# A change to a kernel

A Trainium2 kernel in Tile for eight cores. Each change is traced through the code before it is run; then its result is given, and at the end why.

## The inputs

From the reference program:

~~~python
D_MODEL = 2048
BATCH = 1
SEQ = 512
DEPTH = 1
DEC_BATCH = 1
DEC_SEQ = 256
PAST_LEN = 128
MIX_WIDTH = D_MODEL
ATTN_HEAD_DIM = 128
ATTN_WIDTH = MIX_WIDTH // 2
ATTN_HEADS = ATTN_WIDTH // ATTN_HEAD_DIM
DILATED_PATTERNS = ((128, 1), (512, 4), (2048, 16))
ATTN_BLOCK = 64
DN_KEY_DIM = 128
DN_VAL_DIM = 128
DN_VAL_WIDTH = MIX_WIDTH - ATTN_WIDTH
DN_HEADS = DN_VAL_WIDTH // DN_VAL_DIM
DN_KEY_WIDTH = DN_HEADS * DN_KEY_DIM
DN_CONV_CH = 2 * DN_KEY_WIDTH + DN_VAL_WIDTH
CONV_WIDTH = 5
CHUNK = 64
N_DIR = 2
PROJ_SIZES = (ATTN_WIDTH, ATTN_WIDTH, ATTN_WIDTH, ATTN_WIDTH,
              DN_KEY_WIDTH, DN_KEY_WIDTH, DN_VAL_WIDTH, DN_VAL_WIDTH,
              N_DIR * DN_HEADS, N_DIR * DN_HEADS)
PROJ_WIDTH = sum(PROJ_SIZES)
NORM_EPS = 1e-6
NEG_BIG = -1e30
kernel_name = 'hybrid_dilated_attn_gated_deltanet_encoder'
_drawn_inputs = setup_float32
def setup_float32(seed: int = 0) -> dict:
    key = jax.random.key(0)
    ks = jax.random.split(key, 11)
    f32 = jnp.float32
    x_prompt = jax.random.normal(ks[0], (BATCH, SEQ, D_MODEL), f32)
    x_sample = jax.random.normal(ks[1], (DEC_BATCH, DEC_SEQ, D_MODEL), f32)
    norm_in_gain = 1.0 + 0.02 * jax.random.normal(ks[2], (DEPTH, D_MODEL), f32)
    w_in = jax.random.normal(ks[3], (DEPTH, D_MODEL, PROJ_WIDTH), f32) * (D_MODEL ** -0.5)
    conv_w = jax.random.normal(ks[4], (DEPTH, CONV_WIDTH, DN_CONV_CH), f32) * (CONV_WIDTH ** -0.5)
    a_log = jnp.log(jax.random.uniform(ks[5], (DEPTH, N_DIR, DN_HEADS), f32, minval=1.0, maxval=16.0))
    dt = jnp.exp(jax.random.uniform(ks[6], (DEPTH, N_DIR, DN_HEADS), f32,
                                    minval=float(np.log(1e-3)), maxval=float(np.log(1e-1))))
    dt_bias = dt + jnp.log(-jnp.expm1(-dt))
    delta_norm_gain = 1.0 + 0.02 * jax.random.normal(ks[7], (DEPTH, DN_VAL_DIM), f32)
    w_out = jax.random.normal(ks[8], (DEPTH, MIX_WIDTH, D_MODEL), f32) * (MIX_WIDTH ** -0.5)
    final_norm_gain = 1.0 + 0.02 * jax.random.normal(ks[9], (D_MODEL,), f32)
    return {'x_prompt': x_prompt, 'x_sample': x_sample, 'norm_in_gain': norm_in_gain, 'w_in': w_in,
            'conv_w': conv_w, 'a_log': a_log, 'dt_bias': dt_bias, 'delta_norm_gain': delta_norm_gain,
            'w_out': w_out, 'final_norm_gain': final_norm_gain}
def setup_float32(seed=0):
    import zlib
    import numpy as np
    out = dict(_drawn_inputs(seed))
    spreads = {}
    factors = {'norm_in_gain': 4.217, 'delta_norm_gain': 6.963, 'final_norm_gain': 2.786}
    for name, (base, spread) in spreads.items():
        noise = np.random.default_rng([zlib.crc32(name.encode()), seed]).standard_normal(out[name].shape)
        drawn = base * np.exp(spread * noise) if base else spread * noise
        out[name] = jnp.asarray(drawn.astype(out[name].dtype))
    for name, factor in factors.items():
        out[name] = (out[name] * factor).astype(out[name].dtype)
    return out
def setup_inputs():
    return {k: jnp.asarray(v).astype(jnp.bfloat16) for k, v in setup_float32(0).items()}
~~~

## The kernel

This version passes the check below. Parts that the changes do not touch are left out, as marked.

~~~python
import math
import numpy as np
import concourse.bass as bass
from concourse import mybir
BF = mybir.dt.bfloat16
F32 = mybir.dt.float32
ALU = mybir.AluOpType
ACT = mybir.ActivationFunctionType
D = 2048
KT = 16
NT = 6
NINST = 12
BIG = 1e30
def input_shard_spec():
    return {}
def _np_bf16(a):
    import ml_dtypes
    return np.ascontiguousarray(a).astype(ml_dtypes.bfloat16)
def _bias_strips():
    p = np.arange(128)[:, None]
    f = np.arange(896)[None, :]
    d = np.abs(f - 384 - p)
    c = (d <= 64).astype(np.float64) + ((d % 4 == 0) & (d <= 256)) + ((d % 16 == 0) & (d <= 1024))
    strips = []
    for h in range(8):
        slope = 2.0 ** (-(h + 1))
        v = np.where(c > 0, -slope * d + np.log(np.maximum(c, 1)), -BIG) * math.sqrt(128.0)
        strips.append(v)
    return np.stack(strips).astype(np.float32)
def _merge_masks():
    p = np.arange(128)[:, None]
    f = np.arange(128)[None, :]
    out = np.zeros((2, 7, 128, 128))
    for li, b in enumerate([1, 2, 4, 8, 16, 32, 64]):
        same = (p // (2 * b)) == (f // (2 * b))
        plow = (p // b) % 2
        flow = (f // b) % 2
        out[0, li] = same & (plow == 1) & (flow == 0)
        out[1, li] = same & (plow == 0) & (flow == 1)
    return out
def kernel(tc, ins, outs):
    nc = tc.nc
    pid = nc.partition_id()
    V, S, G, PE = nc.vector, nc.scalar, nc.gpsimd, nc.tensor
    p = np.arange(128)[:, None]
    f = np.arange(128)[None, :]
    strips_d = nc.inline_tensor(_bias_strips(), name="c_strips")
    f32c = np.zeros((128, 2, 128), np.float32)
# ... lines 49 to 51 left out
    mm = _merge_masks()
    bfc = np.zeros((128, 7, 128))
    bfc[:, 0] = p == f
    bfc[:, 1] = 1.0
    bfc[:, 2] = p <= f
    bfc[:, 3] = p >= f
    bfc[:, 4] = (p // 32) == (f // 32)
    bfc[:, 5] = mm[1, 5]
    bfc[:, 6] = mm[0, 5]
    bfc_d = nc.inline_tensor(_np_bf16(bfc), name="c_bf")
    ident_d = nc.inline_tensor(_np_bf16(np.eye(128)), name="c_id")
    cmp_c = np.zeros((128, 11, 32))
    cmp_c[:, 0] = (p % 32) == f[:, :32]
    for d in range(2):
        for li in range(5):
            full = mm[d, li]
            for q in range(4):
                blk = full[q * 32:(q + 1) * 32, q * 32:(q + 1) * 32]
                cmp_c[q * 32:(q + 1) * 32, 1 + d * 5 + li] = blk.T if li == 0 else -blk
    cmp_d = nc.inline_tensor(_np_bf16(cmp_c), name="c_cmp")
    x_p, x_s, w_in, conv_w = ins["x_prompt"], ins["x_sample"], ins["w_in"], ins["conv_w"]
    w_out = ins["w_out"]
    def xrows(t):
        return x_p[0, t * 128:(t + 1) * 128, :] if t < 4 else x_s[0, (t - 4) * 128:(t - 3) * 128, :]
    ctx = []
    def pool(**kw):
        cm = tc.tile_pool(**kw)
        ctx.append(cm)
        return cm.__enter__()
    C = pool(name="const", bufs=1)
    X = pool(name="xw", bufs=1)
    R3 = pool(name="rot", bufs=6)
    psA = pool(name="psA", bufs=4, space=bass.MemoryType.PSUM)
    psB = pool(name="psB", bufs=4, space=bass.MemoryType.PSUM)
    def bank(dtype=F32, pl=None):
        pl = pl or psB
        n = 512 if dtype == F32 else 1024
        return pl.tile([128, n], dtype, name="bk")
    wblk = {}
    G_AQ, G_AK, G_AV, G_AG, G_DQ, G_DK, G_DV, G_DG = range(8)
    SLOT = {G_AV: 4096, G_DG: 8192, G_AG: 12288, G_AQ: 16384, G_AK: 20480, G_DK: 24576, G_DQ: 28672, G_DV: 32768}
    def load_w(g):
        w = X.tile([128, KT, 128], BF, name=f"w{g}", offset=SLOT[g])
        nc.sync.dma_start(out=w[:], in_=w_in[0, :, bass.ds(pid * 128 + g * 1024, 128)].rearrange("(k p) c -> p k c", p=128))
        wblk[g] = w
    xraw = X.tile([128, KT, 768], BF, name="xraw", offset=0)
    PAIRS = ((512, x_s, 0), (0, x_p, 0), (256, x_p, 256))
    def load_xT(pi, kh):
        lo, src, r0 = PAIRS[pi]
        nc.sync.dma_start_transpose(out=xraw[:, kh * 8:(kh + 1) * 8, lo:lo + 256],
                                    in_=src[0, r0:r0 + 256, kh * 1024:(kh + 1) * 1024])
    idt = C.tile([128, 128], BF, name="idt")
    nc.sync.dma_start(out=idt[:], in_=ident_d[:, :])
    ident = idt[:]
    rows_t = C.tile([32, 128], BF, name="rows")
    nc.sync.dma_start(out=rows_t[0:16, :], in_=ins["norm_in_gain"][0, :].rearrange("(k c) -> k c", c=128))
    load_w(G_DK)
    load_xT(0, 0)
    load_xT(0, 1)
    load_xT(1, 0)
    load_xT(1, 1)
    load_xT(2, 0)
    load_xT(2, 1)
    for g in range(3):
        nc.sync.dma_start(out=rows_t[16 + g * 5:21 + g * 5, :], in_=conv_w[0, :, bass.ds(pid * 128 + g * 1024, 128)])
    nc.sync.dma_start(out=rows_t[31:32, :], in_=ins["delta_norm_gain"][:, :])
    wab = C.tile([128, KT, 32], BF, name="wab")
    nc.sync.dma_start(out=wab[:], in_=w_in[0, :, 8192:8224].rearrange("(k p) c -> p k c", p=128))
    al_t = C.tile([128, 2, 8], BF, name="al")
    nc.sync.dma_start(out=al_t[:], in_=ins["a_log"][0:1, :, :].broadcast_to([128, 2, 8]))
    dt_t = C.tile([128, 2, 8], BF, name="dt")
    nc.sync.dma_start(out=dt_t[:], in_=ins["dt_bias"][0:1, :, :].broadcast_to([128, 2, 8]))
    load_w(G_DQ)
    bfc_t = C.tile([128, 7, 128], BF, name="bfc")
    nc.sync.dma_start(out=bfc_t[:], in_=bfc_d[:, :, :])
    f32c_t = C.tile([128, 2, 128], F32, name="f32c")
    nc.sync.dma_start(out=f32c_t[:], in_=f32c_d[:, :, :])
    cmp_t = C.tile([128, 11, 32], BF, name="cmp")
    nc.sync.dma_start(out=cmp_t[:], in_=cmp_d[:, :, :])
    load_w(G_DV)
    for g in (G_AQ, G_AK, G_AV):
        load_w(g)
    strip = C.tile([128, 896], F32, name="strip")
    nc.sync.dma_start(out=strip[:], in_=strips_d[bass.ds(pid, 1), :, :].rearrange("o p f -> p (o f)"))
    for g in (G_AG, G_DG):
        load_w(g)
    xres = C.tile([128, NT, 256], BF, name="xres")
    nc.sync.dma_start(out=xres[:, 0:4, :], in_=x_p[0, :, bass.ds(pid * 256, 256)].rearrange("(t p) c -> p t c", p=128))
    nc.sync.dma_start(out=xres[:, 4:6, :], in_=x_s[0, :, bass.ds(pid * 256, 256)].rearrange("(t p) c -> p t c", p=128))
    fgain = C.tile([128, 256], BF, name="fgain")
    nc.sync.dma_start(out=fgain[:], in_=ins["final_norm_gain"][bass.ds(pid * 256, 256)].unsqueeze(0).broadcast_to([128, 256]))
    wo = X.tile([128, KT, 256], BF, name="wo", offset=0)
    nc.sync.dma_start(out=wo[:], in_=w_out[0, :, bass.ds(pid * 256, 256)].rearrange("(k p) c -> p k c", p=128))
    pw = C.tile([128, 1], F32, name="pw")
    G.memset(pw[:], -0.5)
    ones_t = C.tile([128, 1], BF, name="ones_t")
    G.memset(ones_t[:], 1.0)
    Ze = C.tile([128, NINST, 128], BF, name="Ze")
    Xe = C.tile([128, NINST, 128], BF, name="Xe")
    Ye = C.tile([128, NINST, 128], BF, name="Ye")
    G.memset(Ze[:], 0.0)
    G.memset(Xe[:], 0.0)
    G.memset(Ye[:], 0.0)
    def rsqrt_cols(out, in_, n):
        G.tensor_tensor(out, in_, pw[:].broadcast_to([128, n]), op=ALU.pow)
    def flat(ap):
        return ap.rearrange("p a b -> p (a b)")
    def hilo(col, n):
        hl = R3.tile([128, 2, n], BF, name=f"hl{n}")
        V.tensor_copy(hl[:, 0, :], col)
        V.tensor_tensor(hl[:, 1, :], col, hl[:, 0, :], op=ALU.subtract)
        return hl
    def row_bcast(ps, col, n):
        hl = hilo(col, n)
        for i in range(n):
            for h in range(2):
                PE.matmul(ps[:, i * 128:(i + 1) * 128], lhsT=hl[:, h, i:i + 1].broadcast_to([128, 128]), rhs=ident,
                          start=(h == 0), stop=(h == 1))
    last_act = {}
    def act_after(inst, *keys):
        for k in keys:
            for prev in last_act.get(k, []):
                tc.add_manual_dep(inst.ins, prev.ins.name,
                                  mybir.DependencyInfo(mybir.DependencyClass.NoSync, mybir.DependencyReason.DATA),
                                  reason="table order")
        return inst
    def act_mark(key, inst):
        last_act.setdefault(key, []).append(inst)
        return inst
    rstd = C.tile([128, NT], F32, name="rstd")
    rowb = C.tile([128, 768], F32, name="rowb")
    xT = C.tile([128, KT, 768], BF, name="xT", tag="big")
    cols = C.tile([128, 32], F32, name="cols")
    bkc = bank(BF)
    PE.transpose(bkc[:, 0:16], rows_t[0:16, :], ident[0:16, 0:16])
    V.tensor_copy(cols[:, 0:16], bkc[:, 0:16])
    def prep_pair(pi):
        lo = PAIRS[pi][0]
        t0 = lo // 128
        bs = bank(F32, psA)
        for kh in range(2):
            sq = R3.tile([128, 8, 256], BF, name="sqx", tag="r4")
            S.activation(sq[:], xraw[:, kh * 8:(kh + 1) * 8, lo:lo + 256], ACT.Square)
            for k in range(kh * 8, kh * 8 + 8):
                V.tensor_scalar(xT[:, k, lo:lo + 256], xraw[:, k, lo:lo + 256], cols[:, k:k + 1], None, op0=ALU.mult)
            for ti in range(2):
                for k in range(8):
                    PE.matmul(bs[:, kh * 2 + ti:kh * 2 + ti + 1], lhsT=sq[:, k, ti * 128:(ti + 1) * 128], rhs=ones_t[:],
                              start=(k == 0), stop=(k == 7))
        ms = R3.tile([128, 4], F32, name="ms")
        V.tensor_scalar(ms[:], bs[:, 0:4], 1.0 / D, 0.5e-6, op0=ALU.mult, op1=ALU.add)
        V.tensor_tensor(ms[:, 0:2], ms[:, 0:2], ms[:, 2:4], op=ALU.add)
        rsqrt_cols(rstd[:, t0:t0 + 2], ms[:, 0:2], 2)
        br = bank(F32, psA)
        row_bcast(br, rstd[:, t0:t0 + 2], 2)
        S.copy(rowb[:, lo:lo + 256], br[:, 0:256])
    WIDE = ((512, 256), (0, 512))
    def project(g, evac, order=WIDE):
        for lo, n in order:
            b = bank(F32, psA)
            for k in range(KT):
                PE.matmul(b[:, 0:n], lhsT=wblk[g][:, k, :], rhs=xT[:, k, lo:lo + n], start=(k == 0), stop=(k == KT - 1))
            evac(b[:, 0:n], lo, n)
    PADW = 512 + 4 + 256 + 4
    conv2 = {}
    cin = {}
    def conv_proj(gi, g, order=WIDE):
        buf = C.tile([128, PADW], BF, name=f"cin{gi}")
        cin[gi] = buf
        G.memset(buf[:, 0:2], 0.0)
        G.memset(buf[:, 514:518], 0.0)
        G.memset(buf[:, 774:776], 0.0)
        def ev(ps, lo, n):
            off = 518 if lo == 512 else 2 + lo
            V.tensor_tensor(buf[:, off:off + n], ps, rowb[:, lo:lo + n], op=ALU.mult)
        for o in order:
            project(g, ev, (o,))
            yield
    def conv_act(gi, lo, n, *after):
        if gi not in conv2:
            conv2[gi] = C.tile([128, 768], BF, name=f"cv{gi}")
        o, buf = conv2[gi], cin[gi]
        off = 0 if lo == 0 else 516
        b = bank()
        for tap in range(5):
            PE.matmul(b[:, 0:n], lhsT=diag[:, gi * 5 + tap, :], rhs=buf[:, off + tap:off + tap + n],
                      start=(tap == 0), stop=(tap == 4))
        th = R3.tile([128, 512], F32, name="th", tag="r4")
        act_mark(f"tanh{gi}", act_after(S.activation(th[:, 0:n], b[:, 0:n], ACT.Tanh, scale=0.5), *after))
        V.scalar_tensor_tensor(o[:, lo:lo + n], th[:, 0:n], 1.0, b[:, 0:n], op0=ALU.add, op1=ALU.mult)
    wsel = C.tile([128, KT, 4], BF, name="wsel")
    ab = C.tile([128, NT, 4], F32, name="ab")
    babs = bank(F32, psB)
    def ab_pair(t0):
        for t in (t0, t0 + 1):
            for k in range(KT):
                PE.matmul(babs[:, t * 4:(t + 1) * 4], lhsT=xT[:, k, t * 128:(t + 1) * 128], rhs=wsel[:, k, :],
                          start=(k == 0), stop=(k == KT - 1))
    kproj = conv_proj(1, G_DK, ((512, 256), (0, 256), (256, 256)))
    prep_pair(0)
    next(kproj)
    prep_pair(1)
    next(kproj)
    prep_pair(2)
    next(kproj)
    bkc2 = bank(BF)
    PE.transpose(bkc2[:, 0:32], rows_t[:, :], ident[0:32, 0:32])
    V.tensor_copy(cols[:, 16:32], bkc2[:, 16:32])
    dngain = C.tile([128, 1], F32, name="dngain")
    V.tensor_scalar(dngain[:], cols[:, 31:32], 0.5, None, op0=ALU.mult)
    diag = C.tile([128, 15, 128], BF, name="diag", tag="d4")
    for j in (5, 6, 7, 8, 9):
        V.tensor_scalar(diag[:, j, :], ident, cols[:, 16 + j:17 + j], None, op0=ALU.mult)
    for j in (0, 1, 2, 3, 4, 10, 11, 12, 13, 14):
        G.tensor_scalar(diag[:, j, :], ident, cols[:, 16 + j:17 + j], None, op0=ALU.mult)
    V.tensor_copy(wsel[:], wab[:, :, bass.ds(pid, 25)][:, :, 0:25:8])
    ab_pair(4)
    ab_pair(0)
    ab_pair(2)
    V.tensor_tensor(ab[:], babs[:, 0:NT * 4].rearrange("p (t c) -> p t c", c=4),
                    rstd[:].unsqueeze(2).broadcast_to([128, NT, 4]), op=ALU.mult)
    abv = ab[:].rearrange("p t c -> p c t")
    z = C.tile([128, 2, NT], F32, name="z")
    alc = C.tile([128, 2], F32, name="alc")
    V.tensor_copy(alc[:], al_t[:, :, bass.ds(pid, 1)].rearrange("p a b -> p (a b)"))
    dtc = C.tile([128, 2], F32, name="dtc")
    V.tensor_copy(dtc[:], dt_t[:, :, bass.ds(pid, 1)].rearrange("p a b -> p (a b)"))
    V.tensor_tensor(z[:], abv[:, 2:4, :], dtc[:].unsqueeze(2).broadcast_to([128, 2, NT]), op=ALU.add)
    nz = C.tile([128, 2, NT], F32, name="nz")
    V.tensor_scalar(nz[:], z[:], -1.0, None, op0=ALU.mult)
    V.tensor_tensor(nz[:], nz[:], z[:], op=ALU.min)
    S.activation(nz[:], nz[:], ACT.Exp)
    act_mark("preln", S.activation(alc[:], alc[:], ACT.Exp))
    beta = C.tile([128, 2, NT], F32, name="beta")
    act_mark("preln", S.activation(beta[:], abv[:, 0:2, :], ACT.Exp, scale=-1.0))
    act_mark("ln", act_after(S.activation(nz[:], nz[:], ACT.Ln, bias=1.0), "preln"))
    V.scalar_tensor_tensor(z[:], z[:], 0.0, nz[:], op0=ALU.max, op1=ALU.add)
    V.tensor_scalar(alc[:], alc[:], -1.0, None, op0=ALU.mult)
    gg = C.tile([128, 2, NT], F32, name="gg")
    V.tensor_tensor(gg[:], z[:], alc[:].unsqueeze(2).broadcast_to([128, 2, NT]), op=ALU.mult)
    ghl = C.tile([128, 2, 2, NT], BF, name="ghl")
    V.tensor_copy(ghl[:, 0], gg[:])
    V.tensor_tensor(ghl[:, 1], gg[:], ghl[:, 0], op=ALU.subtract)
    V.tensor_scalar(beta[:], beta[:], 1.0, None, op0=ALU.add)
    V.reciprocal(beta[:], beta[:])
    hbeta = C.tile([128, 2, NT], F32, name="hbeta")
    V.tensor_scalar(hbeta[:], beta[:], 0.5, None, op0=ALU.mult)
    knT = C.tile([128, 768], BF, name="knT")
    for lo, n in WIDE:
        nt, t0 = n // 128, lo // 128
        conv_act(1, lo, n, "ln")
        sqk = R3.tile([128, 512], BF, name="sqk", tag="r2")
        S.activation(sqk[:, 0:n], conv2[1][:, lo:lo + n], ACT.Square)
        bq = bank()
        for i in range(nt):
            PE.matmul(bq[:, i:i + 1], lhsT=sqk[:, i * 128:(i + 1) * 128], rhs=ones_t[:], start=True, stop=True)
        kn = R3.tile([128, 4], F32, name="kn")
        V.tensor_scalar(kn[:, 0:nt], bq[:, 0:nt], 4e-6, None, op0=ALU.add)
        kr = R3.tile([128, 4], F32, name="kr")
        rsqrt_cols(kr[:, 0:nt], kn[:, 0:nt], nt)
        br = bank()
        row_bcast(br, kr[:, 0:nt], nt)
        V.tensor_tensor(knT[:, lo:lo + n], conv2[1][:, lo:lo + n], br[:, 0:n], op=ALU.mult)
    gccol = C.tile([128, 2, NT], F32, name="gccol")
    gcrow = C.tile([128, 2, NT, 128], F32, name="gcrow")
    for d in range(2):
        lm = bfc_t[:, 2 + d, :]
        b = bank()
        for h in range(2):
            PE.matmul(b[:, 0:NT], lhsT=lm, rhs=ghl[:, h, d, :], start=(h == 0), stop=(h == 1))
        V.tensor_copy(gccol[:, d, :], b[:, 0:NT])
        for t0, n in ((4, 2), (0, 4)):
            b = bank()
            for i in range(n):
                for h in range(2):
                    PE.matmul(b[:, i * 128:(i + 1) * 128], lhsT=ghl[:, h, d, t0 + i:t0 + i + 1].broadcast_to([128, 128]),
                              rhs=lm, start=(h == 0), stop=(h == 1))
            S.copy(gcrow[:, d, t0:t0 + n, :].rearrange("p a b -> p (a b)"), b[:, 0:n * 128])
    ET = C.tile([128, 2, NT, 128], BF, name="ET", tag="et3")
    for d in range(2):
        ex = R3.tile([128, NT, 128], F32, name="ex", tag="r4")
        for t in range(NT):
            V.scalar_tensor_tensor(ex[:, t, :], gcrow[:, d, t, :], gccol[:, d, t:t + 1], f32c_t[:, d, :],
                                   op0=ALU.subtract, op1=ALU.add)
        act_after(S.activation(ET[:, d], ex[:], ACT.Exp), "ln")
    M = C.tile([128, 2, NT, 128], BF, name="M", tag="a3")
    for t0, n in ((4, 2), (0, 4)):
# ... lines 339 to 348 left out
    Mb = C.tile([128, NINST, 128], BF, name="Mb", tag="mbu")
    V.tensor_tensor(Mb[:], Mv, bfc_t[:, 4:5, :].broadcast_to([128, NINST, 128]), op=ALU.mult)
    M32 = C.tile([128, NINST, 128], BF, name="M32", tag="m32")
# ... lines 352 to 354 left out
    egc = C.tile([128, 2, NT], F32, name="egc")
    act_after(S.activation(egc[:], gccol[:], ACT.Exp), "ln")
    gl = C.tile([128, 2, NT], F32, name="gl")
    V.tensor_copy(gl[:, 0, :], gcrow[:, 0, :, 127])
    V.tensor_copy(gl[:, 1, :], gcrow[:, 1, :, 0])
    kdec = C.tile([128, 2, NT], F32, name="kdec")
    V.tensor_tensor(kdec[:], gl[:], gccol[:], op=ALU.subtract)
    act_after(S.activation(kdec[:], kdec[:], ACT.Exp), "ln")
    egl = C.tile([128, 2, NT], F32, name="egl")
    act_after(S.activation(egl[:], gl[:], ACT.Exp), "ln")
    def q32(q):
        return slice(q * 32, (q + 1) * 32)
    def vtrans(dst, src):
        V.transpose(flat(dst[:]), flat(src[:]))
    def expand(dst, src, plan):
        for q, ds_, on_act in plan:
            (S.copy if on_act else V.tensor_copy)(dst[q32(q), ds_, q32(q)], src[q32(q), ds_, :])
    ALLI = slice(0, NINST)
    FULLPLAN = ((0, ALLI, False), (1, ALLI, True), (2, ALLI, False), (3, ALLI, False))
    mc = C.tile([128, NINST, 32], BF, name="mc")
    for q in range(4):
        ps = q32(q)
        V.tensor_tensor(mc[ps].rearrange("p (d t) f -> p d t f", d=2), M[ps, :, :, q32(q)],
                        cmp_t[ps, 1:11:5, :].unsqueeze(2).broadcast_to([32, 2, 6, 32]), op=ALU.mult)
    Zc = C.tile([128, NINST, 32], BF, name="Zc0")
    Xc = C.tile([128, NINST, 32], BF, name="Xc0")
# ... lines 381 to 383 left out
    for li in range(1, 5):
# ... lines 385 to 387 left out
        Yc = R3.tile([128, NINST, 32], BF, name="Yc", tag="r2")
# ... lines 389 to 394 left out
        Xn = C.tile([128, NINST, 32], BF, name=f"Xc{li}")
        S.copy(flat(Xn[:]), b2[:, 0:384])
        Xc = Xn
        Zc = C.tile([128, NINST, 32], BF, name=f"Zc{li}")
        vtrans(Zc, Xc)
        expand(Ze, Zc, FULLPLAN)
    DI = (slice(0, 6), slice(6, 12))
# ... lines 402 to 407 left out
    Yc = R3.tile([128, NINST, 32], BF, name="Yc", tag="r2")
    V.tensor_copy(flat(Yc[:]), b[:, 0:384])
    for d in range(2):
        for j, (hi, lo) in enumerate(HI32[d]):
# ... lines 412 to 421 left out
        hi, lo = HI32[d][d]
        V.tensor_scalar(Xe[q32(hi), DI[d], q32(lo)], b2v[q32(hi), DI[d], :], -1.0, None, op0=ALU.mult)
    for d in range(2):
        for j, (hi, lo) in enumerate(HI32[d]):
# ... lines 426 to 432 left out
        lo, hi = H64[d], H64[1 - d]
# ... lines 434 to 440 left out
        src = b2[lo, 0:384].rearrange("p (i f) -> p i f", f=64)
# ... lines 442 to 447 left out
    for _ in conv_proj(2, G_DV):
        pass
    for _ in conv_proj(0, G_DQ):
        pass
    ktok = C.tile([128, NT, 128], BF, name="ktok")
    dvtok = C.tile([128, NT, 128], BF, name="dvtok")
    def to_tok(src, dst):
        b = bank(BF)
        for t in range(NT):
            PE.transpose(b[:, t * 128:(t + 1) * 128], src[:, t * 128:(t + 1) * 128], ident)
        S.copy(dst[:].rearrange("p a b -> p (a b)"), b[:, 0:768])
    to_tok(knT, ktok)
    runs = ((0, 5, 1), (1, 4, 1), (0, 1, 3), (1, 0, 3))
    def inst(d, t):
        return d * 6 + t
    kg = C.tile([128, NINST, 128], BF, name="kg")
    Kd = C.tile([128, NINST, 128], BF, name="Kd")
    for d, t0, n in runs:
# ... lines 466 to 470 left out
    for lo, n in WIDE:
        conv_act(2, lo, n, "ln")
    to_tok(conv2[2], dvtok)
    for lo, n in WIDE:
        conv_act(0, lo, n, "ln")
    q2 = conv2[0]
    sqq = C.tile([128, 768], BF, name="sqq")
    S.activation(sqq[:], q2[:], ACT.Square, scale=0.128)
    qrow = C.tile([128, 2, NT, 128], BF, name="qrow", tag="q3")
    act_after(S.activation(qrow[:], gcrow[:], ACT.Exp), "ln")
    qe = C.tile([128, 2, 768], BF, name="qe")
    for d in range(2):
        V.tensor_tensor(qe[:, d, :], q2[:], qrow[:, d].rearrange("p a b -> p (a b)"), op=ALU.mult)
    inT = C.tile([128, 2, NT, 128], BF, name="inT")
    for t0, n in ((4, 2), (0, 4)):
# ... lines 486 to 492 left out
    U = C.tile([128, NINST, 128], BF, name="U", tag="mbu")
    W = C.tile([128, NINST, 128], BF, name="W", tag="m32")
    for i0, n in groups:
        d, t0 = i0 // 6, i0 % 6
# ... lines 497 to 501 left out
    for d, t0, n in runs:
# ... lines 503 to 507 left out
    MT = C.tile([128, NINST, 128], BF, name="MT", tag="x64")
# ... lines 509 to 515 left out
    for d, seq in ((0, (4, 5)), (1, (5, 4)), (0, (0, 1, 2, 3)), (1, (3, 2, 1, 0))):
        prev = None
        for n, t in enumerate(seq[:-1]):
# ... lines 519 to 523 left out
            st = C.tile([128, 128], BF, name=f"St{d}_{seq[n + 1]}")
# ... lines 525 to 527 left out
    QeT = C.tile([128, NINST, 128], BF, name="QeT", tag="et3")
    for d, t0, n in runs:
# ... lines 530 to 533 left out
    oT = C.tile([128, 768], F32, name="oT", tag="oT")
    orow = C.tile([128, 768], F32, name="orow", tag="orow")
    for tiles, base, slen in (((4, 5), 512, 256), ((0, 1, 2, 3), 0, 512)):
        nt = len(tiles)
        b = bank()
        for n, t in enumerate(tiles):
            o = b[:, n * 128:(n + 1) * 128]
            ops = []
            for d in range(2):
                i = inst(d, t)
                ops.append((U[:, i, :], inT[:, d, t, :]))
                if (d, t) in St:
                    ops.append((St[(d, t)][:], QeT[:, i, :]))
            for m, (l_, r_) in enumerate(ops):
                PE.matmul(o, lhsT=l_, rhs=r_, start=(m == 0), stop=(m == len(ops) - 1))
        sq = R3.tile([128, 512], BF, name="osq", tag="r2")
        S.activation(sq[:, 0:slen], b[:, 0:slen], ACT.Square)
        V.tensor_scalar(oT[:, base:base + slen], b[:, 0:slen], dngain[:], None, op0=ALU.mult)
        b2 = bank()
        for n, t in enumerate(tiles):
            PE.matmul(b2[:, n:n + 1], lhsT=sq[:, n * 128:(n + 1) * 128], rhs=ones_t[:], start=True, stop=False)
            PE.matmul(b2[:, n:n + 1], lhsT=sqq[:, t * 128:(t + 1) * 128], rhs=ones_t[:], start=False, stop=True)
        om = R3.tile([128, 4], F32, name="om")
        V.tensor_scalar(om[:, 0:nt], b2[:, 0:nt], 1.0 / 128, 128 * 4e-12, op0=ALU.mult, op1=ALU.add)
        orr = R3.tile([128, 4], F32, name="orr")
        rsqrt_cols(orr[:, 0:nt], om[:, 0:nt], nt)
        br = bank()
        row_bcast(br, orr[:, 0:nt], nt)
        V.tensor_tensor(orow[:, base:base + slen], oT[:, base:base + slen], br[:, 0:slen], op=ALU.mult)
    aqT = C.tile([128, 768], BF, name="aqT")
    akT = C.tile([128, 768], BF, name="akT")
    sdg = C.tile([128, 768], BF, name="sdg")
    sag = C.tile([128, 768], BF, name="sag")
    mixA = C.tile([128, 768], BF, name="mixA")
    mixD = C.tile([128, 768], BF, name="mixD")
    def row_ev(dst):
        return lambda ps, lo, n: V.tensor_tensor(dst[:, lo:lo + n], ps, rowb[:, lo:lo + n], op=ALU.mult)
    project(G_AK, row_ev(akT))
    project(G_AQ, row_ev(aqT))
    vtok = C.tile([128, NT, 128], BF, name="vtok")
    for t0, n in ((4, 2), (0, 4)):
        b = bank(F32, psA)
        for i in range(n):
            for k in range(KT):
                PE.matmul(b[:, i * 128:(i + 1) * 128], lhsT=xT[:, k, (t0 + i) * 128:(t0 + i + 1) * 128], rhs=wblk[G_AV][:, k, :],
                          start=(k == 0), stop=(k == KT - 1))
        for i in range(n):
            S.activation(vtok[:, t0 + i, :], b[:, i * 128:(i + 1) * 128], ACT.Copy, scale=rstd[:, t0 + i:t0 + i + 1])
    PTs = {}
    def softmax(tiles, base, slen):
        nk = slen // 128
        PT = C.tile([128, nk, slen], BF, name=f"PT{base}", tag=("d4" if base == 0 else "PT1"))
        PTs[base] = PT
        for qi, t in enumerate(tiles):
            b = bank()
            PE.matmul(b[:, 0:slen], lhsT=aqT[:, t * 128:(t + 1) * 128], rhs=akT[:, base:base + slen], start=True, stop=True)
            s = R3.tile([128, 512], F32, name="s", tag="r4")
            mx = R3.tile([128, 1], F32, name="mx")
            off = 384 - 128 * qi
            V.tensor_tensor_reduce(out=s[:, 0:slen], in0=b[:, 0:slen], in1=strip[:, off:off + slen], op0=ALU.add, op1=ALU.max,
                                   scale=128.0 ** -0.5, scalar=-3e38, accum_out=mx[:])
            V.tensor_scalar(mx[:], mx[:], -1.0, None, op0=ALU.mult)
            pr = R3.tile([128, 512], BF, name="pr", tag="r2")
            l = R3.tile([128, 1], F32, name="l")
            act_after(S.activation(pr[:, 0:slen], s[:, 0:slen], ACT.Exp, bias=mx[:], accum_out=l[:]), "ln")
            V.reciprocal(l[:], l[:])
            V.tensor_scalar(pr[:, 0:slen], pr[:, 0:slen], l[:], 0.5, op0=ALU.mult, op1=ALU.mult)
            b = bank(BF)
            for kt in range(nk):
                PE.transpose(b[:, kt * 128:(kt + 1) * 128], pr[:, kt * 128:(kt + 1) * 128], ident)
            S.copy(PT[:, :, qi * 128:(qi + 1) * 128], b[:, 0:slen].rearrange("p (a b) -> p a b", b=128))
    def gate_ev(dst):
        def ev(ps, lo, n):
            gp = R3.tile([128, 512], F32, name="gp", tag="r4")
            V.tensor_tensor(gp[:, 0:n], ps, rowb[:, lo:lo + n], op=ALU.mult)
            th = R3.tile([128, 512], F32, name="th", tag="r4")
            act_after(S.activation(th[:, 0:n], gp[:, 0:n], ACT.Tanh, scale=0.5), "ln")
            V.scalar_tensor_tensor(dst[:, lo:lo + n], th[:, 0:n], 1.0, gp[:, 0:n], op0=ALU.add, op1=ALU.mult)
        return ev
    SEQS = (((4, 5), 512, 256), ((0, 1, 2, 3), 0, 512))
    for sq_ in SEQS:
        softmax(*sq_)
    project(G_AG, gate_ev(sag))
    for tiles, base, slen in SEQS:
        nk = slen // 128
        b = bank()
        for kt in range(nk):
            PE.matmul(b[:, 0:slen], lhsT=vtok[:, tiles[kt], :], rhs=PTs[base][:, kt, :], start=(kt == 0), stop=(kt == nk - 1))
        V.tensor_tensor(mixA[:, base:base + slen], b[:, 0:slen], sag[:, base:base + slen], op=ALU.mult)
    project(G_DG, gate_ev(sdg))
    for _, base, slen in SEQS:
        V.tensor_tensor(mixD[:, base:base + slen], orow[:, base:base + slen], sdg[:, base:base + slen], op=ALU.mult)
    allA = X.tile([128, 8, 768], BF, name="allA", offset=24576)
    allDp = X.tile([128, 8, 512], BF, name="allDp", offset=8192)
    allDs = X.tile([128, 8, 256], BF, name="allDs", offset=16384)
    PW = 2 * 256 + 4
    pieces = ((4, 5), (0, 1), (2, 3))
    ybig = C.tile([128, 3, 8, PW], BF, name="ybig", tag="big")
    yall = [ybig[:, i] for i in range(3)]
    ysend = [C.tile([128, PW], BF, name=f"ysend{i}") for i in range(3)]
    yssq = C.tile([128, NT], F32, name="yssq")
    grp = [list(range(8))]
    with tc.collective(replica_groups=grp, shared_outs=[allA[:], allDp[:], allDs[:]] + yall, sems=6) as cc:
        def bcast(j, dst, src):
            inc = cc.remote_dma_broadcast_einops(dst, src, remote_sem=cc.sems[j], repeat="R p f -> S p R f")
            cc.wait_inc(cc.sems[j], inc, acquire=[dst])
        bcast(0, allA[:], mixA[:])
        bcast(1, allDs[:], mixD[:, 512:768])
        bcast(2, allDp[:], mixD[:, 0:512])
        for pi, tiles in enumerate(pieces):
            for ti, t in enumerate(tiles):
                b = bank()
                for k in range(16):
                    if k < 8:
                        l_ = allA[:, k, t * 128:(t + 1) * 128]
                    elif t >= 4:
                        l_ = allDs[:, k - 8, (t - 4) * 128:(t - 3) * 128]
                    else:
                        l_ = allDp[:, k - 8, t * 128:(t + 1) * 128]
                    PE.matmul(b[:, 0:256], lhsT=l_, rhs=wo[:, k, :], start=(k == 0), stop=(k == 15))
                y = R3.tile([128, 256], F32, name="y", tag="r2")
                V.tensor_tensor(y[:], b[:, 0:256], xres[:, t, :], op=ALU.add)
                jk = R3.tile([128, 256], BF, name="jk", tag="r2")
                S.activation(jk[:], y[:], ACT.Square, accum_out=yssq[:, t:t + 1])
                V.tensor_tensor(ysend[pi][:, ti * 256:(ti + 1) * 256], y[:], fgain[:], op=ALU.mult)
                V.tensor_copy(ysend[pi][:, 512 + ti:513 + ti], yssq[:, t:t + 1])
                V.tensor_tensor(ysend[pi][:, 514 + ti:515 + ti], yssq[:, t:t + 1], ysend[pi][:, 512 + ti:513 + ti], op=ALU.subtract)
            bcast(3 + pi, yall[pi], ysend[pi][:])
    for pi, tiles in enumerate(pieces):
        ya = yall[pi]
        tot = R3.tile([128, 2], F32, name="tot")
        V.tensor_reduce(tot[:], ya[:, :, 512:516].rearrange("p r (h t) -> p t h r", t=2), axis=mybir.AxisListType.XY, op=ALU.add)
        V.tensor_scalar(tot[:], tot[:], 1.0 / D, 1e-6, op0=ALU.mult, op1=ALU.add)
        rf = R3.tile([128, 2], F32, name="rf")
        rsqrt_cols(rf[:], tot[:], 2)
        for ti, t in enumerate(tiles):
            yo = R3.tile([128, 8, 256], BF, name="yo", tag="r4")
            V.tensor_scalar(yo[:], ya[:, :, ti * 256:(ti + 1) * 256], rf[:, ti:ti + 1], None, op0=ALU.mult)
            dst = outs[0][0, t * 128:(t + 1) * 128, :] if t < 4 else outs[1][0, (t - 4) * 128:(t - 3) * 128, :]
            nc.sync.dma_start(out=dst, in_=yo[:].rearrange("p a b -> p (a b)"))
    for cm in reversed(ctx):
        cm.__exit__(None, None, None)
~~~

## The check

Each version is built for the chip and then run in the instruction-level simulator with its race detector on. The run must end, and the outputs must be finite and agree with the reference within bounds. A version can fail by a data race, a semaphore race, a deadlock, NaN or inf, wrong values, a read of memory that it has not written, or a refusal by the build. The simulator fills memory that was never written with NaN and refuses most reads of bytes that still belong to an earlier tile. Tile gives a tile its slot at its first write; tiles of one tag take their slots in the order in which the code first writes them, while other ready work may be reordered; a deadlock over slots is found when the kernel is built. The race detector takes semaphore waits and drains, with what follows from them, as order. Queue order serves between TensorE's matmuls and transposes, except in the row-tile case below; on another engine it does not order a compute instruction's write after an earlier compute instruction's read, whatever the distance. It also counts as data races, when nothing orders them, two engines on one PSUM bank and 32-partition quadrant, reads included; two matmuls from different row tiles of one tiling mode into one bank and quadrant; and two Pool instructions in which different Q7 cores both read or both write the same 16 partitions, the cores being counted from each operand's start partition. A wait on an engine's compute instruction covers its earlier compute instructions. Most reads of SBUF or PSUM bytes last written under another tensor's name are refused, padding included.

## Change 1, to the kernel above

~~~diff
--- before.py
+++ after.py
@@ -81,55 +81,54 @@
     C = pool(name="const", bufs=1)
     X = pool(name="xw", bufs=1)
     R3 = pool(name="rot", bufs=6)
-    psA = pool(name="psA", bufs=4, space=bass.MemoryType.PSUM)
-    psB = pool(name="psB", bufs=4, space=bass.MemoryType.PSUM)
+    psA = pool(name="psA", bufs=3, space=bass.MemoryType.PSUM)
+    psB = pool(name="psB", bufs=3, space=bass.MemoryType.PSUM)
+    psC = pool(name="psC", bufs=2, space=bass.MemoryType.PSUM)
     def bank(dtype=F32, pl=None):
         pl = pl or psB
         n = 512 if dtype == F32 else 1024
         return pl.tile([128, n], dtype, name="bk")
     wblk = {}
     G_AQ, G_AK, G_AV, G_AG, G_DQ, G_DK, G_DV, G_DG = range(8)
-    SLOT = {G_AV: 4096, G_DG: 8192, G_AG: 12288, G_AQ: 16384, G_AK: 20480, G_DK: 24576, G_DQ: 28672, G_DV: 32768}
+    SLOT = {G_DG: 0, G_AG: 4096, G_DK: 8192, G_DQ: 12288, G_DV: 16384, G_AK: 20480, G_AQ: 24576, G_AV: 28672}
     def load_w(g):
         w = X.tile([128, KT, 128], BF, name=f"w{g}", offset=SLOT[g])
         nc.sync.dma_start(out=w[:], in_=w_in[0, :, bass.ds(pid * 128 + g * 1024, 128)].rearrange("(k p) c -> p k c", p=128))
         wblk[g] = w
-    xraw = X.tile([128, KT, 768], BF, name="xraw", offset=0)
+    def gain_w(g, eng):
+        eng.tensor_tensor(wblk[g][:], wblk[g][:], gcols.unsqueeze(2).broadcast_to([128, KT, 128]), op=ALU.mult)
+    xT = C.tile([128, KT, 768], BF, name="xT", tag="big")
     PAIRS = ((512, x_s, 0), (0, x_p, 0), (256, x_p, 256))
-    def load_xT(pi, kh):
+    def load_xT(pi):
         lo, src, r0 = PAIRS[pi]
-        nc.sync.dma_start_transpose(out=xraw[:, kh * 8:(kh + 1) * 8, lo:lo + 256],
-                                    in_=src[0, r0:r0 + 256, kh * 1024:(kh + 1) * 1024])
+        nc.sync.dma_start_transpose(out=xT[:, :, lo:lo + 256], in_=src[0, r0:r0 + 256, :])
     idt = C.tile([128, 128], BF, name="idt")
     nc.sync.dma_start(out=idt[:], in_=ident_d[:, :])
     ident = idt[:]
     rows_t = C.tile([32, 128], BF, name="rows")
     nc.sync.dma_start(out=rows_t[0:16, :], in_=ins["norm_in_gain"][0, :].rearrange("(k c) -> k c", c=128))
+    load_xT(0)
     load_w(G_DK)
-    load_xT(0, 0)
-    load_xT(0, 1)
-    load_xT(1, 0)
-    load_xT(1, 1)
-    load_xT(2, 0)
-    load_xT(2, 1)
+    load_xT(1)
+    wab = C.tile([128, KT, 32], BF, name="wab")
+    nc.sync.dma_start(out=wab[:], in_=w_in[0, :, 8192:8224].rearrange("(k p) c -> p k c", p=128))
+    load_xT(2)
     for g in range(3):
         nc.sync.dma_start(out=rows_t[16 + g * 5:21 + g * 5, :], in_=conv_w[0, :, bass.ds(pid * 128 + g * 1024, 128)])
     nc.sync.dma_start(out=rows_t[31:32, :], in_=ins["delta_norm_gain"][:, :])
-    wab = C.tile([128, KT, 32], BF, name="wab")
-    nc.sync.dma_start(out=wab[:], in_=w_in[0, :, 8192:8224].rearrange("(k p) c -> p k c", p=128))
+    load_w(G_DQ)
+    bfc_t = C.tile([128, 7, 128], BF, name="bfc")
+    nc.sync.dma_start(out=bfc_t[:], in_=bfc_d[:, :, :])
     al_t = C.tile([128, 2, 8], BF, name="al")
     nc.sync.dma_start(out=al_t[:], in_=ins["a_log"][0:1, :, :].broadcast_to([128, 2, 8]))
     dt_t = C.tile([128, 2, 8], BF, name="dt")
     nc.sync.dma_start(out=dt_t[:], in_=ins["dt_bias"][0:1, :, :].broadcast_to([128, 2, 8]))
-    load_w(G_DQ)
-    bfc_t = C.tile([128, 7, 128], BF, name="bfc")
-    nc.sync.dma_start(out=bfc_t[:], in_=bfc_d[:, :, :])
     f32c_t = C.tile([128, 2, 128], F32, name="f32c")
     nc.sync.dma_start(out=f32c_t[:], in_=f32c_d[:, :, :])
+    load_w(G_DV)
     cmp_t = C.tile([128, 11, 32], BF, name="cmp")
     nc.sync.dma_start(out=cmp_t[:], in_=cmp_d[:, :, :])
-    load_w(G_DV)
-    for g in (G_AQ, G_AK, G_AV):
+    for g in (G_AK, G_AQ, G_AV):
         load_w(g)
     strip = C.tile([128, 896], F32, name="strip")
     nc.sync.dma_start(out=strip[:], in_=strips_d[bass.ds(pid, 1), :, :].rearrange("o p f -> p (o f)"))
@@ -140,7 +139,7 @@
     nc.sync.dma_start(out=xres[:, 4:6, :], in_=x_s[0, :, bass.ds(pid * 256, 256)].rearrange("(t p) c -> p t c", p=128))
     fgain = C.tile([128, 256], BF, name="fgain")
     nc.sync.dma_start(out=fgain[:], in_=ins["final_norm_gain"][bass.ds(pid * 256, 256)].unsqueeze(0).broadcast_to([128, 256]))
-    wo = X.tile([128, KT, 256], BF, name="wo", offset=0)
+    wo = X.tile([128, KT, 256], BF, name="wo", offset=8192)
     nc.sync.dma_start(out=wo[:], in_=w_out[0, :, bass.ds(pid * 256, 256)].rearrange("(k p) c -> p k c", p=128))
     pw = C.tile([128, 1], F32, name="pw")
     G.memset(pw[:], -0.5)
@@ -180,30 +179,36 @@
         return inst
     rstd = C.tile([128, NT], F32, name="rstd")
     rowb = C.tile([128, 768], F32, name="rowb")
-    xT = C.tile([128, KT, 768], BF, name="xT", tag="big")
     cols = C.tile([128, 32], F32, name="cols")
+    gcols = cols[:, 0:16]
+    wb = psA.tile([128, 512], F32, name="bk")
+    for i in range(14):
+        PE.matmul(wb[:], lhsT=Ze[:, 0, :], rhs=Ze[:, 0:4, :].rearrange("p a b -> p (a b)"), start=True, stop=True)
     bkc = bank(BF)
     PE.transpose(bkc[:, 0:16], rows_t[0:16, :], ident[0:16, 0:16])
     V.tensor_copy(cols[:, 0:16], bkc[:, 0:16])
-    def prep_pair(pi):
+    gain_w(G_DK, V)
+    sqx = {}
+    def ssq_square(pi):
         lo = PAIRS[pi][0]
-        t0 = lo // 128
-        bs = bank(F32, psA)
         for kh in range(2):
             sq = R3.tile([128, 8, 256], BF, name="sqx", tag="r4")
-            S.activation(sq[:], xraw[:, kh * 8:(kh + 1) * 8, lo:lo + 256], ACT.Square)
-            for k in range(kh * 8, kh * 8 + 8):
-                V.tensor_scalar(xT[:, k, lo:lo + 256], xraw[:, k, lo:lo + 256], cols[:, k:k + 1], None, op0=ALU.mult)
-            for ti in range(2):
-                for k in range(8):
-                    PE.matmul(bs[:, kh * 2 + ti:kh * 2 + ti + 1], lhsT=sq[:, k, ti * 128:(ti + 1) * 128], rhs=ones_t[:],
-                              start=(k == 0), stop=(k == 7))
-        ms = R3.tile([128, 4], F32, name="ms")
-        V.tensor_scalar(ms[:], bs[:, 0:4], 1.0 / D, 0.5e-6, op0=ALU.mult, op1=ALU.add)
-        V.tensor_tensor(ms[:, 0:2], ms[:, 0:2], ms[:, 2:4], op=ALU.add)
-        rsqrt_cols(rstd[:, t0:t0 + 2], ms[:, 0:2], 2)
-        br = bank(F32, psA)
-        row_bcast(br, rstd[:, t0:t0 + 2], 2)
+            S.activation(sq[:], xT[:, kh * 8:(kh + 1) * 8, lo:lo + 256], ACT.Square)
+            sqx[(pi, kh)] = sq
+    def ssq_mm(pi):
+        t0 = PAIRS[pi][0] // 128
+        bs = bank(F32, psC)
+        for ti in range(2):
+            for k in range(KT):
+                PE.matmul(bs[:, ti:ti + 1], lhsT=sqx[(pi, k // 8)][:, k % 8, ti * 128:(ti + 1) * 128], rhs=ones_t[:],
+                          start=(k == 0), stop=(k == KT - 1))
+        ms = R3.tile([128, 2], F32, name="ms")
+        V.tensor_scalar(ms[:], bs[:, 0:2], 1.0 / D, 1e-6, op0=ALU.mult, op1=ALU.add)
+        rsqrt_cols(rstd[:, t0:t0 + 2], ms[:], 2)
+    def rowb_mm(pi):
+        lo = PAIRS[pi][0]
+        br = bank(F32, psC)
+        row_bcast(br, rstd[:, lo // 128:lo // 128 + 2], 2)
         S.copy(rowb[:, lo:lo + 256], br[:, 0:256])
     WIDE = ((512, 256), (0, 512))
     def project(g, evac, order=WIDE):
@@ -248,26 +253,36 @@
                 PE.matmul(babs[:, t * 4:(t + 1) * 4], lhsT=xT[:, k, t * 128:(t + 1) * 128], rhs=wsel[:, k, :],
                           start=(k == 0), stop=(k == KT - 1))
     kproj = conv_proj(1, G_DK, ((512, 256), (0, 256), (256, 256)))
-    prep_pair(0)
-    next(kproj)
-    prep_pair(1)
-    next(kproj)
-    prep_pair(2)
-    next(kproj)
-    bkc2 = bank(BF)
-    PE.transpose(bkc2[:, 0:32], rows_t[:, :], ident[0:32, 0:32])
-    V.tensor_copy(cols[:, 16:32], bkc2[:, 16:32])
-    dngain = C.tile([128, 1], F32, name="dngain")
-    V.tensor_scalar(dngain[:], cols[:, 31:32], 0.5, None, op0=ALU.mult)
-    diag = C.tile([128, 15, 128], BF, name="diag", tag="d4")
-    for j in (5, 6, 7, 8, 9):
+    V.tensor_copy(wsel[:], wab[:, :, bass.ds(pid, 25)][:, :, 0:25:8])
+    V.tensor_tensor(wsel[:], wsel[:], gcols.unsqueeze(2).broadcast_to([128, KT, 4]), op=ALU.mult)
+    for pi in range(3):
+        ssq_square(pi)
+    with tc.manual_schedule(engines={mybir.EngineType.PE}):
+        next(kproj)
+        ssq_mm(0)
+        next(kproj)
+        rowb_mm(0)
+        ssq_mm(1)
+        ab_pair(4)
+        ab_pair(0)
+        next(kproj)
+        rowb_mm(1)
+        ab_pair(2)
+        ssq_mm(2)
+        bkc2 = bank(BF)
+        PE.transpose(bkc2[:, 0:32], rows_t[:, :], ident[0:32, 0:32])
+        V.tensor_copy(cols[:, 16:32], bkc2[:, 16:32])
+        dngain = C.tile([128, 1], F32, name="dngain")
+        V.tensor_scalar(dngain[:], cols[:, 31:32], 0.5, None, op0=ALU.mult)
+        diag = C.tile([128, 15, 128], BF, name="diag", tag="d4")
+        for j in (5, 6, 7, 8, 9):
+            V.tensor_scalar(diag[:, j, :], ident, cols[:, 16 + j:17 + j], None, op0=ALU.mult)
+        gain_w(G_DQ, V)
+        rowb_mm(2)
+    for j in (10, 11, 12, 13, 14, 0, 1, 2, 3, 4):
         V.tensor_scalar(diag[:, j, :], ident, cols[:, 16 + j:17 + j], None, op0=ALU.mult)
-    for j in (0, 1, 2, 3, 4, 10, 11, 12, 13, 14):
-        G.tensor_scalar(diag[:, j, :], ident, cols[:, 16 + j:17 + j], None, op0=ALU.mult)
-    V.tensor_copy(wsel[:], wab[:, :, bass.ds(pid, 25)][:, :, 0:25:8])
-    ab_pair(4)
-    ab_pair(0)
-    ab_pair(2)
+    for g in (G_DV, G_AK, G_AQ, G_AV, G_AG, G_DG):
+        gain_w(g, G)
     V.tensor_tensor(ab[:], babs[:, 0:NT * 4].rearrange("p (t c) -> p t c", c=4),
                     rstd[:].unsqueeze(2).broadcast_to([128, NT, 4]), op=ALU.mult)
     abv = ab[:].rearrange("p t c -> p c t")
@@ -284,7 +299,8 @@
     act_mark("preln", S.activation(alc[:], alc[:], ACT.Exp))
     beta = C.tile([128, 2, NT], F32, name="beta")
     act_mark("preln", S.activation(beta[:], abv[:, 0:2, :], ACT.Exp, scale=-1.0))
-    act_mark("ln", act_after(S.activation(nz[:], nz[:], ACT.Ln, bias=1.0), "preln"))
+    i_ln = S.activation(nz[:], nz[:], ACT.Ln, bias=1.0)
+    act_mark("ln", act_after(i_ln, "preln"))
     V.scalar_tensor_tensor(z[:], z[:], 0.0, nz[:], op0=ALU.max, op1=ALU.add)
     V.tensor_scalar(alc[:], alc[:], -1.0, None, op0=ALU.mult)
     gg = C.tile([128, 2, NT], F32, name="gg")
@@ -585,7 +601,7 @@
         PT = C.tile([128, nk, slen], BF, name=f"PT{base}", tag=("d4" if base == 0 else "PT1"))
         PTs[base] = PT
         for qi, t in enumerate(tiles):
-            b = bank()
+            b = bank(F32, psC)
             PE.matmul(b[:, 0:slen], lhsT=aqT[:, t * 128:(t + 1) * 128], rhs=akT[:, base:base + slen], start=True, stop=True)
             s = R3.tile([128, 512], F32, name="s", tag="r4")
             mx = R3.tile([128, 1], F32, name="mx")
@@ -598,7 +614,7 @@
             act_after(S.activation(pr[:, 0:slen], s[:, 0:slen], ACT.Exp, bias=mx[:], accum_out=l[:]), "ln")
             V.reciprocal(l[:], l[:])
             V.tensor_scalar(pr[:, 0:slen], pr[:, 0:slen], l[:], 0.5, op0=ALU.mult, op1=ALU.mult)
-            b = bank(BF)
+            b = bank(BF, psC)
             for kt in range(nk):
                 PE.transpose(b[:, kt * 128:(kt + 1) * 128], pr[:, kt * 128:(kt + 1) * 128], ident)
             S.copy(PT[:, :, qi * 128:(qi + 1) * 128], b[:, 0:slen].rearrange("p (a b) -> p a b", b=128))
@@ -623,9 +639,9 @@
     project(G_DG, gate_ev(sdg))
     for _, base, slen in SEQS:
         V.tensor_tensor(mixD[:, base:base + slen], orow[:, base:base + slen], sdg[:, base:base + slen], op=ALU.mult)
-    allA = X.tile([128, 8, 768], BF, name="allA", offset=24576)
-    allDp = X.tile([128, 8, 512], BF, name="allDp", offset=8192)
-    allDs = X.tile([128, 8, 256], BF, name="allDs", offset=16384)
+    allA = X.tile([128, 8, 768], BF, name="allA", offset=16384)
+    allDp = X.tile([128, 8, 512], BF, name="allDp", offset=28672)
+    allDs = X.tile([128, 8, 256], BF, name="allDs", offset=0)
     PW = 2 * 256 + 4
     pieces = ((4, 5), (0, 1), (2, 3))
     ybig = C.tile([128, 3, 8, PW], BF, name="ybig", tag="big")
@@ -640,19 +656,20 @@
         bcast(0, allA[:], mixA[:])
         bcast(1, allDs[:], mixD[:, 512:768])
         bcast(2, allDp[:], mixD[:, 0:512])
+        acc = [bank(F32, psA) for _ in pieces]
         for pi, tiles in enumerate(pieces):
             for ti, t in enumerate(tiles):
-                b = bank()
-                for k in range(16):
-                    if k < 8:
-                        l_ = allA[:, k, t * 128:(t + 1) * 128]
-                    elif t >= 4:
-                        l_ = allDs[:, k - 8, (t - 4) * 128:(t - 3) * 128]
-                    else:
-                        l_ = allDp[:, k - 8, t * 128:(t + 1) * 128]
-                    PE.matmul(b[:, 0:256], lhsT=l_, rhs=wo[:, k, :], start=(k == 0), stop=(k == 15))
+                for k in range(8):
+                    PE.matmul(acc[pi][:, ti * 256:(ti + 1) * 256], lhsT=allA[:, k, t * 128:(t + 1) * 128], rhs=wo[:, k, :],
+                              start=(k == 0), stop=False)
+        for pi, tiles in enumerate(pieces):
+            for ti, t in enumerate(tiles):
+                b = acc[pi][:, ti * 256:(ti + 1) * 256]
+                for k in range(8):
+                    l_ = allDs[:, k, (t - 4) * 128:(t - 3) * 128] if t >= 4 else allDp[:, k, t * 128:(t + 1) * 128]
+                    PE.matmul(b, lhsT=l_, rhs=wo[:, 8 + k, :], start=False, stop=(k == 7))
                 y = R3.tile([128, 256], F32, name="y", tag="r2")
-                V.tensor_tensor(y[:], b[:, 0:256], xres[:, t, :], op=ALU.add)
+                V.tensor_tensor(y[:], b, xres[:, t, :], op=ALU.add)
                 jk = R3.tile([128, 256], BF, name="jk", tag="r2")
                 S.activation(jk[:], y[:], ACT.Square, accum_out=yssq[:, t:t + 1])
                 V.tensor_tensor(ysend[pi][:, ti * 256:(ti + 1) * 256], y[:], fgain[:], op=ALU.mult)
~~~

### Trace

1. The hunks in order.
 - Pools: psA 4 to 3 banks, psB 4 to 3, new psC with 2.
 - `SLOT` is renumbered, `xraw` is removed, `xT` is filled directly by the transposing DMA, `gain_w` is new, and the loads are reordered.
 - `wo` moves to offset 8192.
 - Preparation: `gcols`, 14 warm-up matmuls into `wb`, and `prep_pair` split into `ssq_square`, `ssq_mm` and `rowb_mm`.
 - Main start-up: `wsel` moves forward, a `manual_schedule` block on PE holds the three `next(kproj)` calls, the diag work moves to Vector, and `gain_w` for six weights goes to Pool.
 - `i_ln` gets a name.
 - Softmax banks move to psC.
 - `allA`, `allDp` and `allDs` get new offsets.
 - Output projection: three banks `acc`, with the A half for all tiles first and the D half after.

2. PSUM totals. 3 + 3 + 2 = 8 banks of 2 KiB, which is the whole of PSUM per partition and no more than before. psB keeps `babs` live through the start-up, with `bkc` and `bkc2` passing through the other two slots. Some left-out lines also call `bank()`, so their peak cannot be counted here.

3. X offsets. One weight is 16*128*2 = 4096 bytes, so the eight fill 0..32768. `wo` (8192) covers 8192..16384, that is `G_DK` and `G_DQ`. `allA` (12288) covers 16384..28672, that is `G_DV`, `G_AK` and `G_AQ`. `allDp` (8192) covers 28672..36864, over `G_AV`. `allDs` (4096) covers 0..4096, over `G_DG`. No two of the late tiles overlap.
 Does `wo`'s DMA block anything? It is the last load on the sync queue and must wait for the projections of DK and DQ. The loads those need stand ahead of it, and only the output stores come later. No cycle appears.

4. Transposing DMAs. All are issued from `nc.sync`, so there is one stream. The source is 256 rows by 2048 bf16 into SBUF, a 2-byte dtype. The Trainium skill's DMA page warns of two transposing streams; there is only one here.

5. New operands. `gain_w` multiplies bf16 SBUF by a broadcast float32 SBUF tile; Pool touches no PSUM in it. `gcols` is `cols[:, 0:16]`, written by `V.tensor_copy(cols[:, 0:16], bkc[:, 0:16])` before `gain_w(G_DK, V)`. The `wb` matmuls read `Ze`, which the earlier `G.memset(Ze[:], 0.0)` wrote. 4*128 = 512 columns fill one bank exactly. These close.

6. `ssq_square`: `xT` is written by the DMA, and three pairs of two halves make six `sqx` tiles under tag `r4`, whose pool has bufs=6. `ssq_mm(2)` reads the last two, and the next `r4` tile is first written later. It fits exactly.

7. psC in the PE block. `ssq_mm(0)` takes slot 0, `rowb_mm(0)` slot 1, `ssq_mm(1)` slot 0 after `bs` is read, `rowb_mm(1)` slot 1 after `S.copy`, then `ssq_mm(2)` and `rowb_mm(2)` alike. None holds its bank across another of its own kind.

8. `rowb` in that block. The first call is `next(kproj)`. `conv_proj` is not in any hunk; it runs `project(g, ev, (o,))` and only then `yield`. `project` ends each trip with `evac(b[:, 0:n], lo, n)`, and `ev` is `V.tensor_tensor(buf[:, off:off + n], ps, rowb[:, lo:lo + n], op=ALU.mult)`. So the first trip emits, with lo=512 and n=256, a Vector read of `rowb[:, 512:768]`.
 Who has written those bytes? The only writer of `rowb` is `S.copy(rowb[:, lo:lo + 256], br[:, 0:256])` in `rowb_mm`. The first `rowb_mm(0)` stands after the second `next(kproj)`. Before, `prep_pair(0)` wrote them ahead of the first trip.

9. The other trips. The second trip reads `rowb[:, 0:256]` before `rowb_mm(1)`, whose pair starts at 0. The third reads `rowb[:, 256:512]` before `rowb_mm(2)`. All three reads precede their writes in trace order.
 Could the scheduling repair this? Dependencies are tracked from the access history in the order of the code, so a later write to the same bytes becomes a write after the read, never its producer. `manual_schedule` names only the PE engine, while the read is on Vector. Nothing makes the evacuation wait for the copy. `rowb` is a C tile with its own name and no earlier write, so its bytes are unwritten (NaN in the simulator), and it does not even have a slot at that read.

10. Output projection, phase one. For pi=0, ti=0: k=0 has start=True on columns 0:256 of `acc[0]`, and k=1..7 add. Then ti=1: k=0 has start=True on columns 256:512 of the same bank. By the skill's PSUM page, a starting matmul clears the written-bits of the whole 2 KiB bank on the quadrants it writes, so columns 0:256 lose their bits and keep their data.

11. Phase two, ti=0: the first matmul has `start=False` onto columns 0:256 with clear bits, so it overwrites and the attention half of that tile is lost. For ti=1 the bits are set and the sum is right. The same happens for pi=1 and pi=2, so by that page's rule tiles 4, 0 and 2 would hold only the D half.

12. Remaining places. The softmax in psC uses a score bank and a transpose bank per trip, two slots for two live tiles. `gain_w` on Pool comes before the projections that use those weights, in code order, with tracked dependencies. `i_ln` changes nothing.

13. Weighing. Two faults stand. The read of `rowb` ahead of its only writer is met first, in the start-up, on every schedule. By the PSUM page's rule, the bank-wide clear in `acc` would give wrong values on the chip, much later. The expected first failure is the read of never-written `rowb`. It could also show as NaN on the way or as a refusal while building, but the unwritten read is its nature.

Verdict before the run: it reads memory that it has not written, or goes out of bounds (chance of passing: 2 in 100).

### Result

The version read memory that it had not written, or went out of bounds.

~~~text
concourse.bass_interp.WorkerFailure: Worker process crashed during simulation: 1 (exit code 1), 2 (exit code 1), 3 (exit code 1), 4 (exit code 1), 5 (exit code 1), 6 (exit code 1), 7 (exit code 1), 8 (exit code 1)
Worker 1 raised RuntimeError: Attempt to read data for sbuf tensor rowb_179 (id: 33) accessed memory that's uninitialized
(The other workers' errors are in this exception's `raised`, and on stderr.)
~~~

## Trying a fix

Steps 8 and 9 found the fault: `rowb` in the message is the tile that all three `next(kproj)` trips read before their `rowb_mm` writes it. The repair must trace each evacuation after its copy. The bank-wide clear of steps 10 and 11 is mended too, with one bank per tile.

~~~diff
--- before.py
+++ after.py
@@ -221,5 +221,5 @@
     conv2 = {}
     cin = {}
-    def conv_proj(gi, g, order=WIDE):
+    def conv_proj(gi, g, order=WIDE, late=None):
         buf = C.tile([128, PADW], BF, name=f"cin{gi}")
         cin[gi] = buf
@@ -231,5 +231,5 @@
             V.tensor_tensor(buf[:, off:off + n], ps, rowb[:, lo:lo + n], op=ALU.mult)
         for o in order:
-            project(g, ev, (o,))
+            project(g, ev if late is None else lambda *a: late.append(lambda: ev(*a)), (o,))
             yield
     def conv_act(gi, lo, n, *after):
@@ -253,5 +253,6 @@
                 PE.matmul(babs[:, t * 4:(t + 1) * 4], lhsT=xT[:, k, t * 128:(t + 1) * 128], rhs=wsel[:, k, :],
                           start=(k == 0), stop=(k == KT - 1))
-    kproj = conv_proj(1, G_DK, ((512, 256), (0, 256), (256, 256)))
+    kevac = []
+    kproj = conv_proj(1, G_DK, ((512, 256), (0, 256), (256, 256)), kevac)
     V.tensor_copy(wsel[:], wab[:, :, bass.ds(pid, 25)][:, :, 0:25:8])
     V.tensor_tensor(wsel[:], wsel[:], gcols.unsqueeze(2).broadcast_to([128, KT, 4]), op=ALU.mult)
@@ -263,4 +264,5 @@
         next(kproj)
         rowb_mm(0)
+        kevac.pop(0)()
         ssq_mm(1)
         ab_pair(4)
@@ -268,4 +270,5 @@
         next(kproj)
         rowb_mm(1)
+        kevac.pop(0)()
         ab_pair(2)
         ssq_mm(2)
@@ -280,4 +283,5 @@
         gain_w(G_DQ, V)
         rowb_mm(2)
+        kevac.pop(0)()
     for j in (10, 11, 12, 13, 14, 0, 1, 2, 3, 4):
         V.tensor_scalar(diag[:, j, :], ident, cols[:, 16 + j:17 + j], None, op0=ALU.mult)
@@ -657,13 +661,13 @@
         bcast(1, allDs[:], mixD[:, 512:768])
         bcast(2, allDp[:], mixD[:, 0:512])
-        acc = [bank(F32, psA) for _ in pieces]
+        acc = [[bank(F32, pl) for pl in (psA, psB)] for _ in pieces]
         for pi, tiles in enumerate(pieces):
             for ti, t in enumerate(tiles):
                 for k in range(8):
-                    PE.matmul(acc[pi][:, ti * 256:(ti + 1) * 256], lhsT=allA[:, k, t * 128:(t + 1) * 128], rhs=wo[:, k, :],
+                    PE.matmul(acc[pi][ti][:, 0:256], lhsT=allA[:, k, t * 128:(t + 1) * 128], rhs=wo[:, k, :],
                               start=(k == 0), stop=False)
         for pi, tiles in enumerate(pieces):
             for ti, t in enumerate(tiles):
-                b = acc[pi][:, ti * 256:(ti + 1) * 256]
+                b = acc[pi][ti][:, 0:256]
                 for k in range(8):
                     l_ = allDs[:, k, (t - 4) * 128:(t - 3) * 128] if t >= 4 else allDp[:, k, t * 128:(t + 1) * 128]
~~~

Each evacuation now follows the `rowb_mm` of its own pair, while the projection matmuls keep their places on PE. Up to two projection banks wait at once in psA, which has three, so no slot cycle should arise. The six accumulators take exactly the three banks of psA and the three of psB, and no other tile of these pools is written after them. A fault in the left-out lines, hidden by the early crash, remains the main risk. Chance of passing: 84 in 100.

The patched version passed the check.

The run confirms that the patched version builds and agrees with the reference, though it was not run on a chip. It does not test the evacuation edits and the six separate banks apart, so neither is proven alone. The patch cures both faults in the program's own order. It keeps the PE sequence of the change and gives up only the packing of two tiles per bank, so three psB banks are held as well.

## Why change 1 failed

The deciding rule is that a read needs an earlier write in code order: dependencies follow the traced order, so a copy traced later becomes a write after the read and supplies no value. The code shows that order, and the message names the unwritten buffer. Before the change, `prep_pair` ended with the copy into `rowb` and stood ahead of each `next(kproj)`.

A chip would be harmed as well: by the code, the key projection would be multiplied by whatever those SBUF bytes held.

The trace in hindsight. Steps 8 and 9 decided it, and the message confirms the buffer. The last clause of step 9, that `rowb` has no slot at that read, did not stop the build: the build went through and the simulator read `rowb` by name, so the operand had an address.

Step 6 holds: six tiles and bufs=6 agree, and the next `r4` tile in the printed code is written after the block.

Steps 10 and 11 named a second fault, the bank-wide clear of written-bits with two groups in one `acc` bank. No run reached it unmended: the read of `rowb` stopped the first, and the patched version gives each of the six tiles its own bank, three from psA and three from psB.

Step 2 left the peak in the left-out lines uncounted; the failing version did build and start simulating, and the patched version passed with the same pools.

To carry over. When an evacuation callback is moved relative to the code that fills its second operand, check in traced order that the operand's bytes are written before the callback is emitted; pinning one engine's order supplies no missing value. When two accumulation groups are left open together, check that they do not share a PSUM bank and quadrant with a starting matmul each.
